# A change to a kernel

A Trainium2 kernel in raw Bass for eight cores. Each change is traced through the code before it is run; then its result is given, and at the end why.

## The inputs

From the reference program:

~~~python
D_MODEL = 2048
BATCH = 8
SEQ = 2048
DEPTH = 1
RET_HEADS = 4
RET_HEAD_DIM = 256
RET_WIDTH = RET_HEADS * RET_HEAD_DIM
RET_CHUNK = 128
RET_ROPE_THETA = 10000.0
MOBA_HEADS = 8
MOBA_HEAD_DIM = 128
MOBA_WIDTH = MOBA_HEADS * MOBA_HEAD_DIM
MOBA_BLOCK = 256
MOBA_TOPK = 3
MOBA_Q_CHUNK = 64
ROPE_THETA = 500000.0
ROT_DIM = MOBA_HEAD_DIM // 4
D_FF = 5632
CONV_WIDTH = 3
EPS = 1e-6
IN_SIZES = (RET_WIDTH, RET_WIDTH, RET_WIDTH, RET_WIDTH,
            MOBA_WIDTH, MOBA_WIDTH, MOBA_WIDTH,
            D_MODEL, D_MODEL)
IN_TOTAL = sum(IN_SIZES)
def setup_inputs(seed: int = 0) -> dict:
    key = jax.random.key(seed)
    ks = jax.random.split(key, 14)
    f32 = jnp.float32
    def normal(k, shape, scale):
        return jax.random.normal(k, shape, f32) * scale
    def gain(k, shape):
        return 1.0 + 0.05 * jax.random.normal(k, shape, f32)
    return {
        "x": jax.random.normal(ks[0], (BATCH, SEQ, D_MODEL), f32),
        "attn_norm_w": gain(ks[1], (DEPTH, D_MODEL)),
        "w_in": normal(ks[2], (DEPTH, D_MODEL, IN_TOTAL), D_MODEL ** -0.5),
        "ret_norm_w": gain(ks[3], (DEPTH, RET_WIDTH)),
        "w_ret_up": normal(ks[4], (DEPTH, RET_WIDTH, D_MODEL), RET_WIDTH ** -0.5),
        "w_moba_up": normal(ks[5], (DEPTH, MOBA_WIDTH, D_MODEL), MOBA_WIDTH ** -0.5),
        "w_out": normal(ks[6], (DEPTH, D_MODEL, D_MODEL), D_MODEL ** -0.5),
        "ffn_norm_w": gain(ks[7], (DEPTH, D_MODEL)),
        "w_ffn_up": normal(ks[8], (DEPTH, D_MODEL, 2 * D_FF), D_MODEL ** -0.5),
        "conv_w": normal(ks[9], (DEPTH, CONV_WIDTH, 2 * D_FF), CONV_WIDTH ** -0.5),
        "conv_b": normal(ks[10], (DEPTH, 2 * D_FF), 0.01),
        "w_ffn_down": normal(ks[11], (DEPTH, D_FF, D_MODEL), D_FF ** -0.5),
        "final_norm_w": gain(ks[12], (D_MODEL,)),
    }
~~~

## The kernel

This version passes the check below. Parts that the changes do not touch are left out, as marked.

~~~python
import math
from contextlib import ExitStack
import numpy as np
import ml_dtypes
import concourse.bass as bass
import concourse.mybir as mybir
from concourse.bass_utils import run_bass_kernel_spmd
F32 = mybir.dt.float32
BF16 = mybir.dt.bfloat16
AF = mybir.ActivationFunctionType
ALU = mybir.AluOpType
AX = mybir.AxisListType
S = 2048
D = 2048
NT = 16
KC = 16
DFF = 5632
NFF = 44
IN_TOTAL = 11264
OFF_RQ, OFF_RK, OFF_RV, OFF_RG, OFF_MQ, OFF_MK, OFF_MV, OFF_GR, OFF_GM = (
    0, 1024, 2048, 3072, 4096, 5120, 6144, 7168, 9216)
# ... lines 22 to 28 stand in the diff
        self.step = step
        self.n = 0
        self.counts = book.setdefault(name, {})
        self.final = book["final"]
    def mark(self, *event):
        self.n += self.step
        self.counts[event] = self.n
        return self.sem, self.step
    def also(self, *event):
        self.counts[event] = self.n
    def at(self, *event):
        return self.sem, (self.counts[event] if self.final else 1)
# ... lines 41 to 103 left out
def sb_size(shape, dtype):
    n = 4 if dtype is F32 else 2
    for d in shape[1:]:
        n *= d
    return (n + 63) // 64 * 64
def lay(nc, k, base, specs):
    for name, shape, dtype in specs:
        k.tile[name] = nc.alloc_sbuf_tensor_at(name, list(shape), dtype, offset=base)
        base += sb_size(shape, dtype)
    assert base <= 229344, base
    return base
def ring(name, n, shape, dtype):
    return [(f"{name}{i}", shape, dtype) for i in range(n)]
def place_tiles(nc, k):
# ... lines 118 to 134 left out
    lay(nc, k, h, [
        ("r_cos", [128, S], F32), ("r_sin", [128, S], F32), ("r_dt", [128, 4, 128], F32), ("r_zeta", [128, 4], F32),
        ("r_epsq", [128, 4, 512], F32), ("r_retw", [128, 8], F32), ("r_qT", [128, 2, S], BF16),
        ("r_kT", [128, 2, S], BF16), ("r_vT", [128, 2, S], BF16), ("r_kTok", [128, NT, 256], BF16),
# ... lines 139 to 157 stand in the diff
    k.psum_full = one("psum_full")
    k.act_out = one("act_out")
    k.dve_out = one("dve_out")
    k.w_in = [one(f"w_in{i}", 16) for i in range(NW)]
    k.const_in = one("const_in", 16)
    k.x_in = [one(f"x_in{i}", 16) for i in range(2)]
    k.swap_in = one("swap_in", 16)
    k.om_out = [one(f"om_out{i}", 16) for i in range(2)]
    k.or_out = one("or_out", 16)
# ... lines 167 to 183 stand in the diff
    for h in range(8):
        for what, off in (("mq", OFF_MQ), ("mk", OFF_MK), ("mv", OFF_MV)):
            plan.append(((what, h), d["w_in"], off + h * 128, KC))
    for h in range(4):
        for what, off in (("rq", OFF_RQ), ("rk", OFF_RK), ("rv", OFF_RV), ("rg", OFF_RG)):
# ... lines 189 to 198 left out
    k.w_plan = plan
    k.w_index = {key: i for i, (key, _, _, _) in enumerate(plan)}
def pe_weights(pe, k, *key):
    i = k.w_index[key]
    pe.wait_ge(*k.w_in[i % NW].at(*key))
    return k.tile[f"wring{i % NW}"]
def pe_norm(pe, k):
    ident = k.tile["ident"]
    pe.wait_ge(*k.const_in.at("base"))
    for t in range(NT):
        xn = k.tile[f"p_xn{t % 2}"]
        pe.wait_ge(*k.dve_out.at("p_xn", t))
        for half in range(2):
            bank = 2 * (t % 2) + half
            pv = k.ps[bank][:].bitcast(BF16)
            if t >= 2:
                pe.wait_ge(*k.act_out.at("p_hT", t - 2, half))
            for c8 in range(8):
                c = half * 8 + c8
                mm = pe.transpose(pv[:, c8 * 128:(c8 + 1) * 128], xn[:, c * 128:(c + 1) * 128], ident[:])
            mm.then_inc(*k.psum_full.mark("p_tr", t, half))
def pe_project(pe, k, wt, bank, j, acts, nk=KC):
    for kc in range(nk):
        mm = pe.matmul(k.ps[bank][:, :], wt[:, kc, :], acts[:, kc, j * 512:(j + 1) * 512],
                       start=(kc == 0), stop=(kc == nk - 1))
    return mm
def pe_moba_heads(pe, k, h):
    T, s = k.tile, h % 2
    for what in ("mq", "mk", "mv"):
        wt = pe_weights(pe, k, what, h)
# ... lines 229 to 243 left out
    for half in range(2):
        pv = k.ps[half][:].bitcast(BF16)
# ... lines 246 to 251 left out
    T, s = k.tile, h % 2
# ... lines 253 to 259 left out
        mm = pe.matmul(k.ps[2][:, t * 8:(t + 1) * 8], T[f"m_qT{s}"][:, t * 128:(t + 1) * 128], T[f"m_kmb{s}"][:, 0:8],
                       start=True, stop=True)
    mm.then_inc(*k.psum_full.mark("m_bscore", h))
def pe_moba_bias(pe, k, h):
    T = k.tile
# ... lines 265 to 276 left out
    T, s = k.tile, h % 2
    j, i = PAIRS[p]
    bank = 4 + p % 2
# ... lines 280 to 286 left out
    mm = pe.matmul(k.ps[bank][:, :], T["m_ind"][:, i // 2, :], T["m_biasT"][:, j * 512:(j + 1) * 512],
                   start=False, stop=not diag)
    if diag:
        mm = pe.matmul(k.ps[bank][:, :], T["ident"][:], T["m_cm"][:, i - 4 * j, :], start=False, stop=True)
    mm.then_inc(*k.psum_full.mark("m_S", h, p))
def pe_moba_att(pe, k, h):
    T, s = k.tile, h % 2
# ... lines 294 to 296 left out
    for p, (j, i) in enumerate(PAIRS):
# ... lines 298 to 303 left out
        E = T[f"m_E{p % 3}"]
        pe.matmul(k.ps[6][:, :], T[f"m_vtok{s}"][:, i, :], E[:], start=(i == 0), stop=last)
        mm = pe.matmul(k.ps[7][:, :], T["ones"][:], E[:], start=(i == 0), stop=last)
# ... lines 307 to 325 left out
        base = 2 * (j % 2)
# ... lines 327 to 337 left out
    T = k.tile
    for what, src in (("r_kTok", "r_kT"), ("r_vtok", "r_vT")):
# ... lines 340 to 354 left out
    T, st = k.tile, n % 2
    cs = slice(n * 128, (n + 1) * 128)
# ... lines 357 to 361 left out
        mm = pe.matmul(k.ps[st][:, 0:128], T["r_kT"][:, c, cs], T["r_qT"][:, c, cs], start=(c == 0), stop=(c == 1))
# ... lines 363 to 370 left out
def pe_ret_b(pe, k, h, n):
    T, st = k.tile, n % 2
    cs = slice(n * 128, (n + 1) * 128)
# ... lines 374 to 380 left out
    for ec in range(2):
        reg = k.ps[4 + st][:, ec * 128:(ec + 1) * 128]
        mm = pe.matmul(reg, T["r_vtok"][:, n, ec * 128:(ec + 1) * 128], T[f"r_PT{st}"][:], start=True, stop=(n == 0))
        if n > 0:
            for c in range(2):
                mm = pe.matmul(reg, T[f"r_Wb{st}"][:, c * 256 + ec * 128:c * 256 + (ec + 1) * 128], T["r_qT"][:, c, cs],
                               start=False, stop=(c == 1))
    mm.then_inc(*k.psum_full.mark("r_O", h, n))
def pe_ret(pe, k):
    T = k.tile
    pe.wait_ge(*k.act_out.at("end", "moba"))
    pe.wait_ge(*k.dve_out.at("end", "moba"))
    for h in range(4):
# ... lines 394 to 404 left out
        for j in range(4):
# ... lines 406 to 409 left out
            for c in range(2):
                mm = pe.matmul(k.ps[j][:, :], T["ones"][:], T["r_vT"][:, c, sl], start=(c == 0), stop=(c == 1))
            mm.then_inc(*k.psum_full.mark("r_ssq", h, j))
    k.psum_full.also("end", "ret")
def pe_merge(pe, k):
    T = k.tile
    pe.wait_ge(*k.act_out.at("end", "ret"))
    pe.wait_ge(*k.dve_out.at("end", "ret"))
    pe.wait_ge(*k.or_in.at("all"))
    pe.wait_ge(*k.om_in.at("all"))
    it = 0
    for c in range(KC):
        ws = [pe_weights(pe, k, what, c) for what in ("gr", "gm", "ru", "mu")]
        for j in range(4):
            base = 4 * (it % 2)
            if it >= 2:
                pe.wait_ge(*k.act_out.at("g_sg", it - 2))
                pe.wait_ge(*k.dve_out.at("g_tt", it - 2))
            pe_project(pe, k, ws[0], base, j, T["hT"])
            pe_project(pe, k, ws[1], base + 1, j, T["hT"]).then_inc(*k.psum_full.mark("g_gate", it))
            pe_project(pe, k, ws[2], base + 2, j, T["g_orA"], 8)
            pe_project(pe, k, ws[3], base + 3, j, T["g_omA"], 8).then_inc(*k.psum_full.mark("g_up", it))
            it += 1
# ... lines 433 to 494 stand in the diff
    pe_ret(pe, k)
    pe_merge(pe, k)
    pe_out(pe, k)
    pe_ffn_up(pe, k)
    pe_ffn_down(pe, k)
def act_rms(act, k, pre, t, xt, junk):
    ss, sd = k.tile[f"{pre}_ss"], k.tile[f"{pre}_sd"]
    act.activation(out=junk[:], in_=xt[:], func=AF.Square, accum_out=ss[:, t:t + 1]).then_inc(
        *k.act_out.mark(f"{pre}_ss", t))
    act.wait_ge(*k.act_out.at(f"{pre}_ss", t))
    act.activation(out=sd[:, t:t + 1], in_=ss[:, t:t + 1], func=AF.Sqrt, scale=1.0 / D,
                   bias=k.tile["epst"][:, 0:1]).then_inc(*k.act_out.mark(f"{pre}_sd", t))
def act_norm(act, k):
    T = k.tile
    act.wait_ge(*k.dve_out.at("eps"))
    for t in range(NT):
        act.wait_ge(*k.x_in[t % 2].at(t))
        act_rms(act, k, "p", t, T[f"p_xt{t % 2}"], T["p_junk"])
        for half in range(2):
            pv = k.ps[2 * (t % 2) + half][:].bitcast(BF16)
# ... lines 515 to 520 left out
    T, s = k.tile, h % 2
    for what, dst in (("mq", f"m_qT{s}"), ("mk", f"m_kT{s}")):
# ... lines 523 to 538 left out
    T = k.tile
# ... lines 540 to 564 left out
def act_ret(act, k):
    T = k.tile
# ... lines 567 to 571 left out
    for h in range(4):
        for what, dst, func in (("rv", "r_vT", AF.Copy), ("rg", "r_gs", AF.Silu)):
# ... lines 574 to 585 left out
        for n in range(NT):
# ... lines 587 to 591 left out
            act.activation(out=T["r_oraw"][:, :, n * 128:(n + 1) * 128],
                           in_=k.ps[4 + n % 2][:, 0:256].rearrange("p (c n) -> p c n", n=128), func=AF.Copy).then_inc(
# ... lines 594 to 600 left out
def act_merge(act, k):
    T = k.tile
    act.wait_ge(*k.psum_full.at("end", "ret"))
    act.wait_ge(*k.dve_out.at("end", "ret"))
    act.wait_ge(*k.or_out.at("all"))
    for it in range(4 * KC):
# ... lines 607 to 670 stand in the diff
    act_ret(act, k)
    act_merge(act, k)
    act_out_stage(act, k)
    act_ffn_up(act, k)
    act_final(act, k)
def dve_rstd(dve, k, pre, t, xt, wbc, out, *done):
    sd, rstd = k.tile[f"{pre}_sd"], k.tile[f"{pre}_rstd"]
    dve.wait_ge(*k.act_out.at(f"{pre}_sd", t))
    dve.reciprocal(rstd[:, t:t + 1], sd[:, t:t + 1]).then_inc(*k.dve_out.mark(f"{pre}_rstd", t))
    dve.wait_ge(*k.dve_out.at(f"{pre}_rstd", t))
    return dve.scalar_tensor_tensor(out=out[:], in0=xt[:], scalar=rstd[:, t:t + 1], in1=wbc[:], op0=ALU.mult,
                                    op1=ALU.mult)
def dve_norm(dve, k):
    T = k.tile
# ... lines 685 to 695 left out
    T, s = k.tile, h % 2
    rr, rp = T["m_rr"], T["m_rp"]
    for what, dst in (("mq", f"m_qT{s}"), ("mk", f"m_kT{s}")):
# ... lines 699 to 720 left out
    for half in range(2):
# ... lines 722 to 726 left out
    T = k.tile
# ... lines 728 to 754 left out
    T, s = k.tile, h % 2
# ... lines 756 to 767 left out
    T = k.tile
# ... lines 769 to 784 left out
    T = k.tile
# ... lines 786 to 804 left out
def dve_ret(dve, k):
    T = k.tile
# ... lines 807 to 812 left out
    for h in range(4):
# ... lines 814 to 847 left out
        for j in range(4):
# ... lines 849 to 857 left out
            for ec in range(2):
                ch = h * 2 + ec
                dve.scalar_tensor_tensor(out=T[f"r_tmp{ec}"][:], in0=T["r_oraw"][:, ec, sl],
                                         scalar=T["r_retw"][:, ch:ch + 1], in1=T["r_nrm"][:], op0=ALU.mult,
                                         op1=ALU.mult).then_inc(*k.dve_out.mark("r_normed", h, j, ec))
                dve.wait_ge(*k.dve_out.at("r_normed", h, j, ec))
                dve.tensor_tensor(out=T["r_kT"][:, ec, sl], in0=T[f"r_tmp{ec}"][:], in1=T["r_gs"][:, ec, sl],
                                  op=ALU.mult).then_inc(*k.dve_out.mark("r_or_half", h, j, ec))
            k.dve_out.also("r_or", h, j)
    k.dve_out.also("end", "ret")
def dve_merge(dve, k):
    T = k.tile
    dve.wait_ge(*k.psum_full.at("end", "ret"))
    dve.wait_ge(*k.act_out.at("end", "ret"))
    dve.wait_ge(*k.or_out.at("all"))
    for c in range(KC):
        mc = T[f"g_mgc{c % 2}"]
        for j in range(4):
            it = 4 * c + j
# ... lines 877 to 956 stand in the diff
    dve_ret(dve, k)
    dve_merge(dve, k)
# ... lines 959 to 965 stand in the diff
        if i >= NW:
            pool.wait_ge(*k.psum_full.at("used", *k.w_plan[i - NW][0]))
# ... lines 968 to 996 stand in the diff
def sp_norm(sp, k):
    d = k.dram
    sp_const(sp, k, (("ident", d["c_ident"]), ("ones", d["c_ones"]),
# ... lines 1000 to 1003 left out
        sp.dma_start(out=k.tile[f"p_xt{t % 2}"][:], in_=d["x"][t * 128:(t + 1) * 128, :]).then_inc(
            *k.x_in[t % 2].mark(t))
def sp_moba(sp, k):
    T, d = k.tile, k.dram
# ... lines 1008 to 1014 left out
        for what in ("mq", "mk"):
# ... lines 1016 to 1022 left out
        sp.dma_start(out=k.om[h * 128:(h + 1) * 128, :], in_=T[f"m_oout{h % 2}"][:]).then_inc(*k.om_out[h % 2].mark(h))
# ... lines 1024 to 1027 left out
    T, d = k.tile, k.dram
# ... lines 1029 to 1041 left out
def sp_merge(sp, k):
    T = k.tile
    sp.wait_ge(*k.psum_full.at("end", "ret"))
    sp.wait_ge(*k.act_out.at("end", "ret"))
    sp.wait_ge(*k.dve_out.at("end", "ret"))
    sp.wait_ge(*k.or_out.at("all"))
# ... lines 1048 to 1137 stand in the diff
    sp_ret(sp, k)
    sp_merge(sp, k)
# ... lines 1140 to 1146 stand in the diff
    k = Kern()
    k.dram = {}
    def din(name, shape, dt=F32):
        k.dram[name] = nc.dram_tensor(name, list(shape), dt, kind="ExternalInput").ap()
# ... lines 1151 to 1166 left out
    k.dram["out"] = nc.dram_tensor("out", [S, D], F32, kind="ExternalOutput").ap()
    def scratch(name, shape, dt):
        return nc.dram_tensor(name, list(shape), dt, kind="Internal").ap()
    k.om = scratch("scr_om", [1024, S], BF16)
    k.oret = scratch("scr_or", [1024, S], BF16)
# ... lines 1172 to 1178 stand in the diff
        place_tiles(nc, k)
        place_signals(nc, k, stack, book)
        pe_program(nc.tensor, k)
        act_program(nc.scalar, k)
# ... lines 1183 to 1210 left out
def kernel(**inputs):
# ... lines 1212 to 1215 left out
    for b in range(8):
        mm = dict(shared)
# ... lines 1218 to 1221 left out
~~~

## The check

Each version is built for the chip and then run in the instruction-level simulator with its race detector on. The run must end, and the outputs must be finite and agree with the reference within bounds. A version can fail by a data race, a semaphore race, a deadlock, NaN or inf, wrong values, a read of memory that it has not written, or a refusal by the build. The simulator fills memory that was never written with NaN and refuses most reads of bytes that still belong to an earlier tile.

## Change 1, to the kernel above

~~~diff
--- before.py
+++ after.py
@@ -22,7 +22,7 @@
 EPS = 1e-6
 NEG = -30000.0
 SCALE = 128.0 ** -0.5
-NW = 8
+NW = 6
 class Signal:
     def __init__(self, nc, stack, book, name, step=1):
         self.sem = stack.enter_context(nc.semaphore(name))
@@ -139,19 +139,27 @@
         ("r_vtok", [128, NT, 256], BF16), ("r_gs", [128, 2, S], BF16), ("r_oraw", [128, 2, S], F32)]
         + ring("r_tmp", 4, [128, 512], F32) + [("r_W", [128, 512], F32)] + ring("r_Wb", 2, [128, 512], BF16)
         + ring("r_PT", 2, [128, 128], BF16) + [("r_nrm", [128, 512], F32)])
-    lay(nc, k, h, [("g_orA", [128, 8, S], BF16), ("g_omA", [128, 8, S], BF16)] + ring("g_sg", 4, [128, 512], F32)
-        + ring("g_tt", 4, [128, 512], F32) + ring("g_mgc", 2, [128, S], BF16))
-    h2 = lay(nc, k, a, [("h2T", [128, KC, S], BF16)])
-    lay(nc, k, h2, [("o_wout", [128, KC, D], BF16), ("o_wbc", [128, D], F32)] + ring("o_mgt", 2, [128, KC * 128], BF16)
-        + ring("o_xb", 2, [128, D], F32) + [("o_xn", [128, D], BF16), ("o_ss", [128, NT], F32),
-                                            ("o_sd", [128, NT], F32), ("o_rstd", [128, NT], F32)])
-    lay(nc, k, h2, [("f_convw", [128, 3 * 88], F32), ("f_convb", [128, 88], F32)]
-        + ring("f_ua", 2, [128, S + 2], F32) + ring("f_ub", 2, [128, S + 2], F32) + ring("f_ya", 2, [128, S], F32)
-        + ring("f_yb", 2, [128, S], F32) + ring("f_g", 2, [128, S], BF16))
-    lay(nc, k, a, ring("d_wd", 2, [128, NFF, 512], BF16) + ring("d_gtt", 3, [128, NFF * 128], BF16)
-        + ring("d_x2q", 3, [128, 512], F32) + ring("d_x3q", 2, [128, 512], F32))
-    lay(nc, k, a, [("e_wbc", [128, D], F32)] + ring("e_x3t", 2, [128, D], F32) + ring("e_ot", 2, [128, D], F32) + [
-        ("e_junk", [128, D], BF16), ("e_ss", [128, NT], F32), ("e_sd", [128, NT], F32), ("e_rstd", [128, NT], F32)])
+    b = lay(nc, k, h, [("g_orA", [128, 8, S], BF16), ("g_omA", [128, 8, S], BF16)])
+    g = lay(nc, k, b, ring("g_sg", 4, [128, 512], F32))
+    w = lay(nc, k, g, ring("g_mgc", 2, [128, S], BF16))
+    m = lay(nc, k, w, [("o_wout0", [128, KC, 512], BF16), ("o_wout1", [128, KC, 512], BF16)])
+    lay(nc, k, m, [("o_mgt0", [128, 14 * 128], BF16), ("o_mgt1", [128, 14 * 128], BF16)])
+    lay(nc, k, a, [("h2T", [128, KC, S], BF16)])
+    lay(nc, k, h, [("o_wout2", [128, KC, 512], BF16), ("o_wout3", [128, KC, 512], BF16)]
+        + ring("o_xb", 3, [128, D], F32) + [("o_wbc", [128, D], F32)])
+    lay(nc, k, b, [("o_xn", [128, D], BF16), ("o_mgt2", [128, 14 * 128], BF16), ("o_ss", [128, NT], F32),
+                   ("o_sd", [128, NT], F32), ("o_rstd", [128, NT], F32)])
+    f = lay(nc, k, h, [("f_ua", [128, S + 2], F32), ("f_ub", [128, S + 2], F32)] + ring("f_ya", 3, [128, 512], F32)
+            + ring("f_yb", 3, [128, 512], F32) + [("f_convw", [128, 3 * 88], F32), ("f_convb", [128, 88], F32)])
+    f = lay(nc, k, f, ring("f_g", 2, [128, S], BF16) + ring("d_gtt", 3, [128, NFF * 128], BF16))
+    top = 229344 - sb_size([128, NFF, 512], BF16)
+    lay(nc, k, f, ring("d_xq", 2, [128, 512], F32))
+    lay(nc, k, top, [("d_wd0", [128, NFF, 512], BF16)])
+    x = lay(nc, k, a, [("d_wd1", [128, NFF, 512], BF16), ("d_wd2", [128, NFF, 512], BF16)])
+    lay(nc, k, x, [("d_xq2", [128, 512], F32), ("d_xq3", [128, 512], F32)])
+    lay(nc, k, a, ring("e_xr", 3, [128, D], F32) + [
+        ("e_wbc", [128, D], F32), ("e_junk", [128, D], BF16), ("e_ss", [128, NT], F32), ("e_sd", [128, NT], F32),
+        ("e_rstd", [128, NT], F32)])
 def place_signals(nc, k, stack, book):
     def one(name, step=1):
         return Signal(nc, stack, book, name, step)
@@ -167,17 +175,17 @@
     k.or_in = one("or_in", 16)
     k.om_in = one("om_in", 16)
     k.mg_out = [one(f"mg_out{i}", 16) for i in range(2)]
-    k.wout_in = one("wout_in", 16)
-    k.mgt_in = [one(f"mgt_in{i}", 16) for i in range(2)]
-    k.xb_in = [one(f"xb_in{i}", 16) for i in range(2)]
-    k.x2_out = [one(f"x2_out{i}", 16) for i in range(2)]
+    k.wout_in = [one(f"wout_in{i}", 16) for i in range(4)]
+    k.mgt_in = [one(f"mgt_in{i}", 16) for i in range(3)]
+    k.xb_in = [one(f"xb_in{i}", 16) for i in range(3)]
+    k.x2_out = [one(f"x2_out{i}", 16) for i in range(3)]
     k.gt_out = [one(f"gt_out{i}", 16) for i in range(2)]
-    k.wd_in = [one(f"wd_in{i}", 16) for i in range(2)]
+    k.wd_in = [one(f"wd_in{i}", 16) for i in range(3)]
     k.gtt_in = [one(f"gtt_in{i}", 16) for i in range(3)]
-    k.x2q_in = [one(f"x2q_in{i}", 16) for i in range(3)]
-    k.x3_out = [one(f"x3_out{i}", 16) for i in range(2)]
-    k.x3_in = [one(f"x3_in{i}", 16) for i in range(2)]
-    k.y_out = [one(f"y_out{i}", 16) for i in range(2)]
+    k.xq_in = [one(f"xq_in{i}", 16) for i in range(4)]
+    k.x3_out = [one(f"x3_out{i}", 16) for i in range(4)]
+    k.xr_in = [one(f"xr_in{i}", 16) for i in range(3)]
+    k.y_out = [one(f"y_out{i}", 16) for i in range(3)]
 def weight_plan(k):
     d = k.dram
     plan = []
@@ -433,62 +441,96 @@
         for what in ("gr", "gm", "ru", "mu"):
             k.psum_full.also("used", what, c)
     k.psum_full.also("end", "merge")
+OUT_ORDER = [(t, cg) for cg in range(4) for t in range(3)] + [(t, cg) for t in range(3, NT) for cg in range(4)]
+OUT_PLACE = {tc: n for n, tc in enumerate(OUT_ORDER)}
+def pe_out_tr(pe, k, t):
+    T = k.tile
+    pe.wait_ge(*k.dve_out.at("o_xn", t))
+    for half in range(2):
+        bank = 4 + 2 * (t % 2) + half
+        pv = k.ps[bank][:].bitcast(BF16)
+        if t >= 2:
+            pe.wait_ge(*k.act_out.at("o_h2T", t - 2, half))
+        for c8 in range(8):
+            c = half * 8 + c8
+            mm = pe.transpose(pv[:, c8 * 128:(c8 + 1) * 128], T["o_xn"][:, c * 128:(c + 1) * 128], T["ident"][:])
+        mm.then_inc(*k.psum_full.mark("o_tr", t, half))
 def pe_out(pe, k):
     T = k.tile
     pe.wait_ge(*k.act_out.at("end", "merge"))
-    pe.wait_ge(*k.dve_out.at("end", "merge"))
-    pe.wait_ge(*k.wout_in.at("all"))
-    for t in range(NT):
-        s = t % 2
-        pe.wait_ge(*k.mgt_in[s].at(t))
-        for cg in range(4):
-            if t >= 1:
-                pe.wait_ge(*k.dve_out.at("o_x2", t - 1, cg))
-            for kc in range(KC):
-                mm = pe.matmul(k.ps[cg][:, :], T[f"o_mgt{s}"][:, kc * 128:(kc + 1) * 128],
-                               T["o_wout"][:, kc, cg * 512:(cg + 1) * 512], start=(kc == 0), stop=(kc == KC - 1))
-            mm.then_inc(*k.psum_full.mark("o_mm", t, cg))
-        pe.wait_ge(*k.dve_out.at("o_xn", t))
-        for half in range(2):
-            bank = 4 + 2 * s + half
-            pv = k.ps[bank][:].bitcast(BF16)
-            if t >= 2:
-                pe.wait_ge(*k.act_out.at("o_h2T", t - 2, half))
-            for c8 in range(8):
-                c = half * 8 + c8
-                mm = pe.transpose(pv[:, c8 * 128:(c8 + 1) * 128], T["o_xn"][:, c * 128:(c + 1) * 128], T["ident"][:])
-            mm.then_inc(*k.psum_full.mark("o_tr", t, half))
+    for n, (t, cg) in enumerate(OUT_ORDER):
+        bank = n % 4
+        if n < 4:
+            pe.wait_ge(*k.dve_out.at("g_tt", 4 * KC - 2))
+        else:
+            pe.wait_ge(*k.dve_out.at("o_x2", *OUT_ORDER[n - 4]))
+        pe.wait_ge(*k.wout_in[cg].at("all"))
+        pe.wait_ge(*k.mgt_in[t % 3].at(t))
+        if n == 0:
+            pe.wait_ge(*k.dve_out.at("g_mg", 4 * (KC - 1) - 1))
+        for kc in range(KC):
+            if kc < 14:
+                lhsT = T[f"o_mgt{t % 3}"][:, kc * 128:(kc + 1) * 128]
+            else:
+                lhsT = T[f"g_mgc{kc % 2}"][:, t * 128:(t + 1) * 128]
+            if n == 0 and kc == 15:
+                pe.wait_ge(*k.dve_out.at("end", "merge"))
+            mm = pe.matmul(k.ps[bank][:, :], lhsT, T[f"o_wout{cg}"][:, kc, :], start=(kc == 0), stop=(kc == KC - 1))
+        mm.then_inc(*k.psum_full.mark("o_mm", t, cg))
+        if (t, cg) == (2, 3):
+            pe_out_tr(pe, k, 0)
+        elif t == 3 and cg == 1:
+            pe_out_tr(pe, k, 1)
+        elif t == 3 and cg == 3:
+            pe_out_tr(pe, k, 2)
+        elif t >= 4 and cg == 2:
+            pe_out_tr(pe, k, t - 1)
     k.psum_full.also("end", "out")
 def pe_ffn_up(pe, k):
     T = k.tile
-    pe.wait_ge(*k.act_out.at("end", "out"))
-    pe.wait_ge(*k.dve_out.at("end", "out"))
-    g = 0
     for c in range(NFF):
-        for what in ("fa", "fb"):
-            wt = pe_weights(pe, k, what, c)
-            for j in range(4):
+        wa, wb = pe_weights(pe, k, "fa", c), pe_weights(pe, k, "fb", c)
+        for j in range(4):
+            for ab, wt in enumerate((wa, wb)):
+                g = 8 * c + 2 * j + ab
+                if c == 0 and ab == 0:
+                    pe.wait_ge(*k.act_out.at("o_h2T", 4 * j + 3, 1))
                 if g >= 8:
                     pe.wait_ge(*k.act_out.at("f_y", g - 8))
+                elif g < 4:
+                    pe.wait_ge(*k.dve_out.at("o_x2", *OUT_ORDER[60 + g]))
+                else:
+                    pe.wait_ge(*k.act_out.at("o_h2T", 14 + (g - 4) // 2, g % 2))
                 pe_project(pe, k, wt, g % 8, j, T["h2T"]).then_inc(*k.psum_full.mark("f_up", g))
-                g += 1
-            k.psum_full.also("used", what, c)
+            if c == 0 and j == 0:
+                pe_out_tr(pe, k, NT - 1)
+        k.psum_full.also("used", "fa", c)
+        k.psum_full.also("used", "fb", c)
     k.psum_full.also("end", "ffn_up")
-SEQ7 = [(q, t) for q in range(4) for t in range(NT)]
+SEQ7 = [(q, t) for q in range(2) for t in range(NT)] + [(q, t) for t in range(NT) for q in (2, 3)]
+WD_OF = (0, 1, 2, 0)
+def gtt_load(n):
+    return n if n < 2 * NT else 2 * NT + (n - 2 * NT) // 2
 def pe_ffn_down(pe, k):
     T = k.tile
-    pe.wait_ge(*k.act_out.at("end", "ffn_up"))
     for n, (q, t) in enumerate(SEQ7):
+        g = gtt_load(n)
         if t == 0:
-            pe.wait_ge(*k.wd_in[q % 2].at(q))
-        pe.wait_ge(*k.gtt_in[n % 3].at(n))
-        if n >= 8:
+            pe.wait_ge(*k.wd_in[WD_OF[q]].at(q))
+        pe.wait_ge(*k.gtt_in[g % 3].at(g))
+        if n < 8:
+            pe.wait_ge(*k.act_out.at("f_y", 8 * NFF - 8 + n))
+        else:
             pe.wait_ge(*k.dve_out.at("d_x3", n - 8))
         for kc in range(NFF):
-            mm = pe.matmul(k.ps[n % 8][:, :], T[f"d_gtt{n % 3}"][:, kc * 128:(kc + 1) * 128], T[f"d_wd{q % 2}"][:, kc, :],
-                           start=(kc == 0), stop=(kc == NFF - 1))
+            if g < 3 and kc >= NFF - 2:
+                if n == 0:
+                    pe.wait_ge(*k.dve_out.at("f_g", kc, 3))
+                lhsT = T[f"f_g{kc % 2}"][:, t * 128:(t + 1) * 128]
+            else:
+                lhsT = T[f"d_gtt{g % 3}"][:, kc * 128:(kc + 1) * 128]
+            mm = pe.matmul(k.ps[n % 8][:, :], lhsT, T[f"d_wd{WD_OF[q]}"][:, kc, :], start=(kc == 0), stop=(kc == NFF - 1))
         mm.then_inc(*k.psum_full.mark("d_mm", n))
-    k.psum_full.also("end", "ffn_down")
 def pe_program(pe, k):
     pe_norm(pe, k)
     pe_moba(pe, k)
@@ -607,64 +649,67 @@
         base, k2 = 4 * (it % 2), 2 * (it % 2)
         act.wait_ge(*k.psum_full.at("g_gate", it))
         if it >= 2:
-            act.wait_ge(*k.dve_out.at("g_tt", it - 2))
+            act.wait_ge(*k.dve_out.at("g_mg", it - 2))
         for i in range(2):
             a = act.activation(out=T[f"g_sg{k2 + i}"][:], in_=k.ps[base + i][:, :], func=AF.Sigmoid)
         a.then_inc(*k.act_out.mark("g_sg", it))
     k.act_out.also("end", "merge")
+def act_out_tr(act, k, t):
+    for half in range(2):
+        act.wait_ge(*k.psum_full.at("o_tr", t, half))
+        act.activation(out=k.tile["h2T"][:, half * 8:(half + 1) * 8, t * 128:(t + 1) * 128],
+                       in_=k.ps[4 + 2 * (t % 2) + half][:].bitcast(BF16).rearrange("p (c n) -> p c n", n=128),
+                       func=AF.Copy).then_inc(*k.act_out.mark("o_h2T", t, half))
 def act_out_stage(act, k):
     T = k.tile
     act.wait_ge(*k.psum_full.at("end", "merge"))
     act.wait_ge(*k.dve_out.at("end", "merge"))
-    act.wait_ge(*k.mg_out[0].at("all"))
-    act.wait_ge(*k.mg_out[1].at("all"))
     for t in range(NT):
-        s = t % 2
-        for cg in range(4):
-            act.wait_ge(*k.dve_out.at("o_x2", t, cg))
+        act.wait_ge(*k.dve_out.at("o_x2", t, 3))
         if t >= 1:
             act.wait_ge(*k.psum_full.at("o_tr", t - 1, 1))
-        act_rms(act, k, "o", t, T[f"o_xb{s}"], T["o_xn"])
-        for half in range(2):
-            act.wait_ge(*k.psum_full.at("o_tr", t, half))
-            act.activation(out=T["h2T"][:, half * 8:(half + 1) * 8, t * 128:(t + 1) * 128],
-                           in_=k.ps[4 + 2 * s + half][:].bitcast(BF16).rearrange("p (c n) -> p c n", n=128),
-                           func=AF.Copy).then_inc(*k.act_out.mark("o_h2T", t, half))
-    k.act_out.also("end", "out")
+        act_rms(act, k, "o", t, T[f"o_xb{t % 3}"], T["o_xn"])
+        if t < NT - 1:
+            act_out_tr(act, k, t)
 def act_ffn_up(act, k):
     T = k.tile
     act.wait_ge(*k.psum_full.at("end", "out"))
-    act.wait_ge(*k.dve_out.at("end", "out"))
-    act.wait_ge(*k.x2_out[0].at("all"))
-    act.wait_ge(*k.x2_out[1].at("all"))
     act.wait_ge(*k.const_in.at("ffn"))
-    g = 0
     for c in range(NFF):
-        s = c % 2
-        for ab in range(2):
-            chn = ab * NFF + c
-            u, y = T[f"f_u{'ab'[ab]}{s}"], T[f"f_y{'ab'[ab]}{s}"]
-            if c >= 2:
-                act.wait_ge(*k.dve_out.at("f_tap", c - 2, ab, 0))
-                act.wait_ge(*k.dve_out.at("f_g", c - 2))
-            for j in range(4):
+        for j in range(4):
+            n = 4 * c + j
+            for ab in range(2):
+                g = 8 * c + 2 * j + ab
+                chn = ab * NFF + c
+                u, y = T["f_u" + "ab"[ab]], T[f"f_y{'ab'[ab]}{n % 3}"]
                 act.wait_ge(*k.psum_full.at("f_up", g))
+                if c >= 1:
+                    act.wait_ge(*k.dve_out.at("f_tap", c - 1, min(j + 1, 3), ab, 0))
+                elif j == 0:
+                    act.wait_ge(*k.dve_out.at("f_halo"))
                 act.activation(out=u[:, 2 + j * 512:2 + (j + 1) * 512], in_=k.ps[g % 8][:, :], func=AF.Copy).then_inc(
                     *k.act_out.mark("f_u", g))
-                act.activation(out=y[:, j * 512:(j + 1) * 512], in_=k.ps[g % 8][:, :], func=AF.Identity,
+                if n >= 3:
+                    act.wait_ge(*k.dve_out.at("f_g", (n - 3) // 4, (n - 3) % 4))
+                act.activation(out=y[:], in_=k.ps[g % 8][:, :], func=AF.Identity,
                                scale=T["f_convw"][:, 2 * 88 + chn:2 * 88 + chn + 1],
                                bias=T["f_convb"][:, chn:chn + 1]).then_inc(*k.act_out.mark("f_y", g))
-                g += 1
-        act.wait_ge(*k.dve_out.at("f_tap", c, 0, 0))
-        act.activation(out=T[f"f_ya{s}"][:], in_=T[f"f_ya{s}"][:], func=AF.Silu).then_inc(*k.act_out.mark("f_silu", c))
+            if n == 0:
+                act_out_tr(act, k, NT - 1)
+            else:
+                act_silu(act, k, n - 1)
+    act_silu(act, k, 4 * NFF - 1)
     k.act_out.also("end", "ffn_up")
+def act_silu(act, k, n):
+    y = k.tile[f"f_ya{n % 3}"]
+    act.wait_ge(*k.dve_out.at("f_tap", n // 4, n % 4, 0, 0))
+    act.activation(out=y[:], in_=y[:], func=AF.Silu).then_inc(*k.act_out.mark("f_silu", n // 4, n % 4))
 def act_final(act, k):
     T = k.tile
-    act.wait_ge(*k.psum_full.at("end", "ffn_down"))
-    act.wait_ge(*k.dve_out.at("end", "ffn_down"))
+    act.wait_ge(*k.psum_full.at("d_mm", 2 * NT - 1))
     for t in range(NT):
-        act.wait_ge(*k.x3_in[t % 2].at(t))
-        act_rms(act, k, "e", t, T[f"e_x3t{t % 2}"], T["e_junk"])
+        act.wait_ge(*k.dve_out.at("d_x3", 2 * NT + 2 * t + 1))
+        act_rms(act, k, "e", t, T[f"e_xr{t % 3}"], T["e_junk"])
 def act_program(act, k):
     act_norm(act, k)
     act_moba(act, k)
@@ -877,80 +922,86 @@
             base, k2 = 4 * (it % 2), 2 * (it % 2)
             dve.wait_ge(*k.psum_full.at("g_up", it))
             dve.wait_ge(*k.act_out.at("g_sg", it))
-            if it >= 2:
-                dve.wait_ge(*k.dve_out.at("g_mg", it - 2))
             for i in range(2):
-                a = dve.tensor_tensor(out=T[f"g_tt{k2 + i}"][:], in0=k.ps[base + 2 + i][:, :], in1=T[f"g_sg{k2 + i}"][:],
-                                      op=ALU.mult)
+                sg = T[f"g_sg{k2 + i}"]
+                a = dve.tensor_tensor(out=sg[:], in0=k.ps[base + 2 + i][:, :], in1=sg[:], op=ALU.mult)
             a.then_inc(*k.dve_out.mark("g_tt", it))
             dve.wait_ge(*k.dve_out.at("g_tt", it))
             if c >= 2 and j == 0:
                 dve.wait_ge(*k.mg_out[c % 2].at(c - 2))
-            dve.tensor_tensor(out=mc[:, j * 512:(j + 1) * 512], in0=T[f"g_tt{k2}"][:], in1=T[f"g_tt{k2 + 1}"][:],
+            dve.tensor_tensor(out=mc[:, j * 512:(j + 1) * 512], in0=T[f"g_sg{k2}"][:], in1=T[f"g_sg{k2 + 1}"][:],
                               op=ALU.add).then_inc(*k.dve_out.mark("g_mg", it))
     k.dve_out.also("end", "merge")
 def dve_out_stage(dve, k):
     T = k.tile
-    dve.wait_ge(*k.const_in.at("out"))
-    for t in range(NT):
-        s = t % 2
-        xb = T[f"o_xb{s}"]
-        dve.wait_ge(*k.xb_in[s].at(t))
-        for cg in range(4):
-            dve.wait_ge(*k.psum_full.at("o_mm", t, cg))
-            dve.tensor_tensor(out=xb[:, cg * 512:(cg + 1) * 512], in0=k.ps[cg][:, :], in1=xb[:, cg * 512:(cg + 1) * 512],
-                              op=ALU.add).then_inc(*k.dve_out.mark("o_x2", t, cg))
-        dve.wait_ge(*k.dve_out.at("o_x2", t, 3))
-        dve_rstd(dve, k, "o", t, xb, T["o_wbc"], T["o_xn"]).then_inc(*k.dve_out.mark("o_xn", t))
-    k.dve_out.also("end", "out")
+    for n, (t, cg) in enumerate(OUT_ORDER):
+        xb = T[f"o_xb{t % 3}"]
+        cs = slice(cg * 512, (cg + 1) * 512)
+        dve.wait_ge(*k.xb_in[t % 3].at(t))
+        dve.wait_ge(*k.psum_full.at("o_mm", t, cg))
+        dve.tensor_tensor(out=xb[:, cs], in0=k.ps[n % 4][:, :], in1=xb[:, cs], op=ALU.add).then_inc(
+            *k.dve_out.mark("o_x2", t, cg))
+        normed = {(2, 3): [0, 1], (3, 1): [2]}.get((t, cg), [t] if t >= 3 and cg == 3 else [])
+        for done in normed:
+            if done == 0:
+                dve.wait_ge(*k.const_in.at("out"))
+            dve_rstd(dve, k, "o", done, T[f"o_xb{done % 3}"], T["o_wbc"], T["o_xn"]).then_inc(
+                *k.dve_out.mark("o_xn", done))
 def dve_ffn_up(dve, k):
     T = k.tile
-    dve.wait_ge(*k.act_out.at("end", "out"))
-    dve.wait_ge(*k.x2_out[0].at("all"))
-    dve.wait_ge(*k.x2_out[1].at("all"))
+    dve.wait_ge(*k.psum_full.at("end", "out"))
     dve.wait_ge(*k.const_in.at("ffn"))
     for ab in "ab":
-        for s in range(2):
-            dve.memset(T[f"f_u{ab}{s}"][:, 0:2], 0.0).then_inc(*k.dve_out.mark("f_halo", ab, s))
-    dve.wait_ge(*k.dve_out.at("f_halo", "b", 1))
+        dve.memset(T["f_u" + ab][:, 0:2], 0.0).then_inc(*k.dve_out.mark("f_halo_" + ab))
+    k.dve_out.also("f_halo")
+    dve.wait_ge(*k.dve_out.at("f_halo"))
+    for s in range(3):
+        dve.wait_ge(*k.x2_out[s].at("all"))
     for c in range(NFF):
-        s = c % 2
-        for ab in range(2):
-            chn = ab * NFF + c
-            u, y = T[f"f_u{'ab'[ab]}{s}"], T[f"f_y{'ab'[ab]}{s}"]
-            dve.wait_ge(*k.act_out.at("f_y", 8 * c + 4 * ab + 3))
-            for tap in (1, 0):
-                off = tap
-                if tap == 0:
-                    dve.wait_ge(*k.dve_out.at("f_tap", c, ab, 1))
-                dve.scalar_tensor_tensor(out=y[:], in0=u[:, off:off + S], scalar=T["f_convw"][:, tap * 88 + chn:tap * 88 + chn + 1],
-                                         in1=y[:], op0=ALU.mult, op1=ALU.add).then_inc(
-                    *k.dve_out.mark("f_tap", c, ab, tap))
-        dve.wait_ge(*k.act_out.at("f_silu", c))
-        dve.wait_ge(*k.dve_out.at("f_tap", c, 1, 0))
-        if c >= 2:
-            dve.wait_ge(*k.gt_out[s].at(c - 2))
-        dve.tensor_tensor(out=T[f"f_g{s}"][:], in0=T[f"f_ya{s}"][:], in1=T[f"f_yb{s}"][:], op=ALU.mult).then_inc(
-            *k.dve_out.mark("f_g", c))
+        for j in range(4):
+            n = 4 * c + j
+            for ab in range(2):
+                chn = ab * NFF + c
+                u, y = T["f_u" + "ab"[ab]], T[f"f_y{'ab'[ab]}{n % 3}"]
+                dve.wait_ge(*k.act_out.at("f_y", 8 * c + 2 * j + ab))
+                for tap in (1, 0):
+                    if tap == 0:
+                        dve.wait_ge(*k.dve_out.at("f_tap", c, j, ab, 1))
+                    dve.scalar_tensor_tensor(out=y[:], in0=u[:, j * 512 + tap:j * 512 + tap + 512],
+                                             scalar=T["f_convw"][:, tap * 88 + chn:tap * 88 + chn + 1], in1=y[:],
+                                             op0=ALU.mult, op1=ALU.add).then_inc(
+                        *k.dve_out.mark("f_tap", c, j, ab, tap))
+            if n >= 1:
+                dve_gate(dve, k, n - 1)
+    dve_gate(dve, k, 4 * NFF - 1)
     k.dve_out.also("end", "ffn_up")
+def dve_gate(dve, k, n):
+    T, c, j = k.tile, n // 4, n % 4
+    dve.wait_ge(*k.act_out.at("f_silu", c, j))
+    dve.wait_ge(*k.dve_out.at("f_tap", c, j, 1, 0))
+    if c >= 2 and j == 0:
+        dve.wait_ge(*k.gt_out[c % 2].at(c - 2))
+    dve.tensor_tensor(out=T[f"f_g{c % 2}"][:, j * 512:(j + 1) * 512], in0=T[f"f_ya{n % 3}"][:], in1=T[f"f_yb{n % 3}"][:],
+                      op=ALU.mult).then_inc(*k.dve_out.mark("f_g", c, j))
 def dve_ffn_down(dve, k):
     T = k.tile
-    for n in range(len(SEQ7)):
+    for n, (q, t) in enumerate(SEQ7):
         dve.wait_ge(*k.psum_full.at("d_mm", n))
-        dve.wait_ge(*k.x2q_in[n % 3].at(n))
-        if n >= 2:
-            dve.wait_ge(*k.x3_out[n % 2].at(n - 2))
-        dve.tensor_tensor(out=T[f"d_x3q{n % 2}"][:], in0=k.ps[n % 8][:, :], in1=T[f"d_x2q{n % 3}"][:],
-                          op=ALU.add).then_inc(*k.dve_out.mark("d_x3", n))
-    k.dve_out.also("end", "ffn_down")
-def dve_final(dve, k):
-    T = k.tile
-    dve.wait_ge(*k.const_in.at("final"))
-    for t in range(NT):
-        s = t % 2
-        if t >= 2:
-            dve.wait_ge(*k.y_out[s].at(t - 2))
-        dve_rstd(dve, k, "e", t, T[f"e_x3t{s}"], T["e_wbc"], T[f"e_ot{s}"]).then_inc(*k.dve_out.mark("e_ot", t))
+        if q < 2:
+            xq = T[f"d_xq{n % 4}"]
+            dve.wait_ge(*k.xq_in[n % 4].at(n))
+            dve.tensor_tensor(out=xq[:], in0=k.ps[n % 8][:, :], in1=xq[:], op=ALU.add).then_inc(
+                *k.dve_out.mark("d_x3", n))
+            continue
+        xr = T[f"e_xr{t % 3}"]
+        cs = slice(q * 512, (q + 1) * 512)
+        dve.wait_ge(*k.xr_in[t % 3].at(t))
+        dve.tensor_tensor(out=xr[:, cs], in0=k.ps[n % 8][:, :], in1=xr[:, cs], op=ALU.add).then_inc(
+            *k.dve_out.mark("d_x3", n))
+        if q == 3:
+            if t == 0:
+                dve.wait_ge(*k.const_in.at("final"))
+            dve_rstd(dve, k, "e", t, xr, T["e_wbc"], xr).then_inc(*k.dve_out.mark("e_y", t))
 def dve_program(dve, k):
     dve_norm(dve, k)
     dve_moba(dve, k)
@@ -959,7 +1010,6 @@
     dve_out_stage(dve, k)
     dve_ffn_up(dve, k)
     dve_ffn_down(dve, k)
-    dve_final(dve, k)
 def pool_ring(pool, k, lo, hi):
     for i in range(lo, hi):
         key, src, col0, nk = k.w_plan[i]
@@ -968,29 +1018,50 @@
         pool.dma_start(out=k.tile[f"wring{i % NW}"][:, 0:nk, :],
                        in_=src[0:nk * 128, col0:col0 + 128].rearrange("(kc p) n -> p kc n", p=128)).then_inc(
             *k.w_in[i % NW].mark(*key))
+def pool_wout(pool, k, cg):
+    for kq in range(4):
+        pool.dma_start(out=k.tile[f"o_wout{cg}"][:, kq * 4:(kq + 1) * 4, :],
+                       in_=k.dram["w_out"][kq * 512:(kq + 1) * 512, cg * 512:(cg + 1) * 512].rearrange(
+                           "(kc p) n -> p kc n", p=128)).then_inc(*k.wout_in[cg].mark("all"))
+def pool_wd(pool, k, q, lo, hi):
+    for kc in range(lo, hi):
+        pool.dma_start(out=k.tile[f"d_wd{WD_OF[q]}"][:, kc, :],
+                       in_=k.dram["w_ffn_down"][kc * 128:(kc + 1) * 128, q * 512:(q + 1) * 512]).then_inc(
+            *k.wd_in[WD_OF[q]].mark(q))
 def pool_program(pool, k):
-    T, d = k.tile, k.dram
-    n_attn = 8 * 3 + 4 * 8 + KC * 4
-    pool_ring(pool, k, 0, n_attn)
+    first_merge = 8 * 3 + 4 * 8
+    n_attn = first_merge + KC * 4
+    pool_ring(pool, k, 0, first_merge + 16)
+    pool.wait_ge(*k.psum_full.at("end", "ret"))
+    pool.wait_ge(*k.act_out.at("end", "ret"))
+    pool.wait_ge(*k.dve_out.at("end", "ret"))
+    pool_wout(pool, k, 0)
+    pool_ring(pool, k, first_merge + 16, first_merge + 24)
+    pool_wout(pool, k, 1)
+    pool_ring(pool, k, first_merge + 24, n_attn)
     pool.wait_ge(*k.psum_full.at("end", "merge"))
-    pool.wait_ge(*k.dve_out.at("end", "merge"))
-    pool.wait_ge(*k.mg_out[0].at("all"))
-    pool.wait_ge(*k.mg_out[1].at("all"))
-    for kc in range(KC):
-        pool.dma_start(out=T["o_wout"][:, kc, :], in_=d["w_out"][kc * 128:(kc + 1) * 128, :],
-                       max_dma_last_dim=4096).then_inc(*k.wout_in.mark("all"))
-    pool_ring(pool, k, n_attn, len(k.w_plan))
+    pool_wout(pool, k, 2)
+    pool_wout(pool, k, 3)
+    pool_ring(pool, k, n_attn, n_attn + NW)
+    pool.wait_ge(*k.psum_full.at("end", "out"))
+    for c in range(NFF):
+        if 2 * c + 2 + NW <= 2 * NFF:
+            pool_ring(pool, k, n_attn + NW + 2 * c, n_attn + NW + 2 * c + 2)
+        else:
+            pool.wait_ge(*k.psum_full.at("used", "fb", c - 3))
+        pool_wd(pool, k, 0, c, c + 1)
     pool.wait_ge(*k.psum_full.at("end", "ffn_up"))
-    pool.wait_ge(*k.dve_out.at("end", "ffn_up"))
-    pool.wait_ge(*k.gt_out[0].at("all"))
-    pool.wait_ge(*k.gt_out[1].at("all"))
-    for q in range(4):
-        if q >= 2:
-            pool.wait_ge(*k.psum_full.at("d_mm", (q - 1) * NT - 1))
-        for kc in range(NFF):
-            pool.dma_start(out=T[f"d_wd{q % 2}"][:, kc, :],
-                           in_=d["w_ffn_down"][kc * 128:(kc + 1) * 128, q * 512:(q + 1) * 512]).then_inc(
-                *k.wd_in[q % 2].mark(q))
+    for n in range(16):
+        if n == 8:
+            pool.wait_ge(*k.act_out.at("end", "ffn_up"))
+            pool.wait_ge(*k.dve_out.at("end", "ffn_up"))
+        if n >= 1:
+            pool.wait_ge(*k.psum_full.at("d_mm", n - 1))
+        q, part = 1 + n // 8, n % 8
+        pool_wd(pool, k, q, NFF * part // 8, NFF * (part + 1) // 8)
+    for n in range(16):
+        pool.wait_ge(*k.psum_full.at("d_mm", NT - 1 + n // 2))
+        pool_wd(pool, k, 3, NFF * n // 16, NFF * (n + 1) // 16)
 def sp_const(sp, k, pairs, event):
     for tile, src in pairs:
         sp.dma_start(out=k.tile[tile][:], in_=src).then_inc(*k.const_in.mark(event))
@@ -1048,90 +1119,108 @@
     for c in range(8):
         sp.dma_start(out=T["g_orA"][:, c, :], in_=k.oret[c * 128:(c + 1) * 128, :]).then_inc(*k.or_in.mark("all"))
         sp.dma_start(out=T["g_omA"][:, c, :], in_=k.om[c * 128:(c + 1) * 128, :]).then_inc(*k.om_in.mark("all"))
-    for c in range(KC):
+    for c in range(KC - 2):
         sp.wait_ge(*k.dve_out.at("g_mg", 4 * c + 3))
         sp.dma_start(out=k.mg[:, :, c * 128:(c + 1) * 128].rearrange("t p n -> p t n"),
                      in_=T[f"g_mgc{c % 2}"][:, :].rearrange("p (t n) -> p t n", n=128)).then_inc(*k.mg_out[c % 2].mark(c))
-        k.mg_out[c % 2].also("all")
+    sp.wait_ge(*k.mg_out[0].at(KC - 4))
+    sp.wait_ge(*k.mg_out[1].at(KC - 3))
 def sp_out(sp, k):
     T, d = k.tile, k.dram
+    def load_mg(t):
+        if t >= 3:
+            sp.wait_ge(*k.psum_full.at("o_mm", t - 3, 3))
+        sp.dma_start(out=T[f"o_mgt{t % 3}"][:], in_=k.mg[t][:, 0:14 * 128]).then_inc(*k.mgt_in[t % 3].mark(t))
+    def load_x(t):
+        if t >= 3:
+            sp.wait_ge(*k.dve_out.at("o_xn", t - 3))
+            sp.wait_ge(*k.x2_out[t % 3].at(t - 3))
+        sp.dma_start(out=T[f"o_xb{t % 3}"][:], in_=d["x"][t * 128:(t + 1) * 128, :]).then_inc(*k.xb_in[t % 3].mark(t))
+    load_mg(0)
+    load_mg(1)
     sp.wait_ge(*k.psum_full.at("end", "merge"))
+    load_x(0)
+    load_x(1)
+    load_x(2)
+    sp.wait_ge(*k.act_out.at("end", "merge"))
     sp.wait_ge(*k.dve_out.at("end", "merge"))
-    sp.wait_ge(*k.mg_out[0].at("all"))
-    sp.wait_ge(*k.mg_out[1].at("all"))
+    load_mg(2)
     sp_const(sp, k, (("o_wbc", d["ffn_norm_w"].partition_broadcast(128)),), "out")
-    def loads(t):
-        s = t % 2
-        if t >= 2:
-            sp.wait_ge(*k.psum_full.at("o_mm", t - 2, 3))
-        sp.dma_start(out=T[f"o_mgt{s}"][:], in_=k.mg[t]).then_inc(*k.mgt_in[s].mark(t))
-        if t >= 2:
-            sp.wait_ge(*k.dve_out.at("o_xn", t - 2))
-            sp.wait_ge(*k.x2_out[s].at(t - 2))
-        sp.dma_start(out=T[f"o_xb{s}"][:], in_=d["x"][t * 128:(t + 1) * 128, :]).then_inc(*k.xb_in[s].mark(t))
-    loads(0)
     for t in range(NT):
-        if t + 1 < NT:
-            loads(t + 1)
         sp.wait_ge(*k.dve_out.at("o_x2", t, 3))
-        sp.dma_start(out=k.x2[t * 128:(t + 1) * 128, :], in_=T[f"o_xb{t % 2}"][:]).then_inc(*k.x2_out[t % 2].mark(t))
-        k.x2_out[t % 2].also("all")
+        sp.dma_start(out=k.x2[t * 128:(t + 1) * 128, :], in_=T[f"o_xb{t % 3}"][:]).then_inc(*k.x2_out[t % 3].mark(t))
+        k.x2_out[t % 3].also("all")
+        if t + 3 < NT:
+            load_mg(t + 3)
+            load_x(t + 3)
 def sp_ffn_up(sp, k):
     T, d = k.tile, k.dram
     sp.wait_ge(*k.psum_full.at("end", "out"))
-    sp.wait_ge(*k.act_out.at("end", "out"))
-    sp.wait_ge(*k.x2_out[0].at("all"))
-    sp.wait_ge(*k.x2_out[1].at("all"))
     sp_const(sp, k, (("f_convw", d["convw_t"]), ("f_convb", d["convb_t"])), "ffn")
     for c in range(NFF):
-        sp.wait_ge(*k.dve_out.at("f_g", c))
+        if c == NFF - 2:
+            for t in range(3):
+                sp.wait_ge(*k.gt_out[0].at(NFF - 4))
+                sp.wait_ge(*k.gt_out[1].at(NFF - 3))
+                sp.dma_start(out=T[f"d_gtt{t}"][:, 0:(NFF - 2) * 128], in_=k.gt[t][:, 0:(NFF - 2) * 128]).then_inc(
+                    *k.gtt_in[t].mark(t))
+        sp.wait_ge(*k.dve_out.at("f_g", c, 3))
         sp.dma_start(out=k.gt[:, :, c * 128:(c + 1) * 128].rearrange("t p n -> p t n"),
                      in_=T[f"f_g{c % 2}"][:, :].rearrange("p (t n) -> p t n", n=128)).then_inc(*k.gt_out[c % 2].mark(c))
         k.gt_out[c % 2].also("all")
 def sp_ffn_down(sp, k):
-    T = k.tile
+    T, d = k.tile, k.dram
     sp.wait_ge(*k.psum_full.at("end", "ffn_up"))
+    sp.wait_ge(*k.act_out.at("end", "ffn_up"))
     sp.wait_ge(*k.dve_out.at("end", "ffn_up"))
     sp.wait_ge(*k.gt_out[0].at("all"))
     sp.wait_ge(*k.gt_out[1].at("all"))
-    def loads(n):
+    def load_gt(g):
+        t = g % NT
+        done = g - 3 if g - 3 < 2 * NT else 2 * NT + 2 * (g - 3 - 2 * NT) + 1
+        sp.wait_ge(*k.psum_full.at("d_mm", done))
+        sp.dma_start(out=T[f"d_gtt{g % 3}"][:], in_=k.gt[t]).then_inc(*k.gtt_in[g % 3].mark(g))
+    def load_xq(n):
         q, t = SEQ7[n]
-        s = n % 3
-        if n >= 3:
-            sp.wait_ge(*k.psum_full.at("d_mm", n - 3))
-            sp.wait_ge(*k.dve_out.at("d_x3", n - 3))
-        sp.dma_start(out=T[f"d_gtt{s}"][:], in_=k.gt[t]).then_inc(*k.gtt_in[s].mark(n))
-        sp.dma_start(out=T[f"d_x2q{s}"][:], in_=k.x2[t * 128:(t + 1) * 128, q * 512:(q + 1) * 512]).then_inc(
-            *k.x2q_in[s].mark(n))
-    loads(0)
-    loads(1)
-    for n, (q, t) in enumerate(SEQ7):
-        if n + 2 < len(SEQ7):
-            loads(n + 2)
+        if n >= 4:
+            sp.wait_ge(*k.x3_out[n % 4].at(n - 4))
+        sp.dma_start(out=T[f"d_xq{n % 4}"][:], in_=k.x2[t * 128:(t + 1) * 128, q * 512:(q + 1) * 512]).then_inc(
+            *k.xq_in[n % 4].mark(n))
+    def load_xr(t):
+        if t >= 3:
+            sp.wait_ge(*k.y_out[t % 3].at(t - 3))
+        xr = T[f"e_xr{t % 3}"]
+        sp.dma_start(out=xr[:, 0:1024], in_=k.x3[t * 128:(t + 1) * 128, :]).then_inc(*k.xr_in[t % 3].mark(t))
+        sp.dma_start(out=xr[:, 1024:2048], in_=k.x2[t * 128:(t + 1) * 128, 1024:2048]).then_inc(*k.xr_in[t % 3].mark(t))
+    load_xq(0)
+    load_xq(1)
+    for n in range(2 * NT):
+        q, t = SEQ7[n]
+        if n >= 1 and n + 2 < 2 * NT + 2:
+            load_gt(n + 2)
+        if n + 2 < 2 * NT:
+            load_xq(n + 2)
         sp.wait_ge(*k.dve_out.at("d_x3", n))
-        sp.dma_start(out=k.x3[t * 128:(t + 1) * 128, q * 512:(q + 1) * 512], in_=T[f"d_x3q{n % 2}"][:]).then_inc(
-            *k.x3_out[n % 2].mark(n))
-        k.x3_out[n % 2].also("all")
-def sp_final(sp, k):
-    T, d = k.tile, k.dram
-    sp.wait_ge(*k.psum_full.at("end", "ffn_down"))
-    sp.wait_ge(*k.dve_out.at("end", "ffn_down"))
-    sp.wait_ge(*k.x3_out[0].at("all"))
-    sp.wait_ge(*k.x3_out[1].at("all"))
+        sp.dma_start(out=k.x3[t * 128:(t + 1) * 128, q * 512:(q + 1) * 512], in_=T[f"d_xq{n % 4}"][:]).then_inc(
+            *k.x3_out[n % 4].mark(n))
+        k.x3_out[n % 4].also("all")
+    sp.wait_ge(*k.psum_full.at("d_mm", 2 * NT - 1))
     sp_const(sp, k, (("e_wbc", d["final_norm_w"].partition_broadcast(128)),), "final")
-    def load(t):
-        if t >= 2:
-            sp.wait_ge(*k.dve_out.at("e_ot", t - 2))
-        sp.dma_start(out=T[f"e_x3t{t % 2}"][:], in_=k.x3[t * 128:(t + 1) * 128, :]).then_inc(*k.x3_in[t % 2].mark(t))
-    load(0)
+    for s in range(4):
+        sp.wait_ge(*k.x3_out[s].at("all"))
+    load_xr(0)
+    load_xr(1)
+    load_xr(2)
     for t in range(NT):
-        if t + 1 < NT:
-            load(t + 1)
-        sp.wait_ge(*k.dve_out.at("e_ot", t))
-        sp.dma_start(out=d["out"][t * 128:(t + 1) * 128, :], in_=T[f"e_ot{t % 2}"][:]).then_inc(*k.y_out[t % 2].mark(t))
-        k.y_out[t % 2].also("all")
-    sp.wait_ge(*k.y_out[0].at("all"))
-    sp.wait_ge(*k.y_out[1].at("all"))
+        if t + 2 < NT:
+            load_gt(2 * NT + t + 2)
+        sp.wait_ge(*k.dve_out.at("e_y", t))
+        sp.dma_start(out=d["out"][t * 128:(t + 1) * 128, :], in_=T[f"e_xr{t % 3}"][:]).then_inc(*k.y_out[t % 3].mark(t))
+        k.y_out[t % 3].also("all")
+        if t + 3 < NT:
+            load_xr(t + 3)
+    for s in range(3):
+        sp.wait_ge(*k.y_out[s].at("all"))
 def sp_program(sp, k):
     sp_norm(sp, k)
     sp_moba(sp, k)
@@ -1140,7 +1229,6 @@
     sp_out(sp, k)
     sp_ffn_up(sp, k)
     sp_ffn_down(sp, k)
-    sp_final(sp, k)
 def build_nc(book):
     consts, _ = _get_consts()
     nc = bass.Bass("TRN2", target_bir_lowering=False)
@@ -1172,7 +1260,7 @@
     k.mg = scratch("scr_mg", [NT, 128, KC * 128], BF16)
     k.x2 = scratch("scr_x2", [S, D], F32)
     k.gt = scratch("scr_gt", [NT, 128, NFF * 128], BF16)
-    k.x3 = scratch("scr_x3", [S, D], F32)
+    k.x3 = scratch("scr_x3", [S, 1024], F32)
     weight_plan(k)
     with ExitStack() as stack:
         k.ps = [stack.enter_context(nc.psum_tensor(f"ps{i}", [128, 512], F32)) for i in range(8)]
~~~

### Trace

1. Hunks in order.
   - `NW = 8` becomes 6.
   - The merge, out, FFN, down and final tiles get new bases (`b`, `g`, `w`, `m`, `f`, `x`, `top`).
   - Signals are re-counted: `wout_in` x4, `mgt_in`/`xb_in`/`x2_out` x3, `wd_in` x3, `xq_in`/`x3_out` x4, `xr_in`/`y_out` x3.
   - PE: `OUT_ORDER`, deferred `pe_out_tr`, interleaved fa/fb, `SEQ7` with a joint tail.
   - ACT: `g_sg` waits `g_mg`; chunked conv; delayed silu.
   - DVE: product in place in `g_sg`; chunked taps; final norm fused into the down stage.
   - Pool: early `o_wout0/1`, `d_wd0` streamed during FFN-up.
   - SP: merged chunks 14 and 15 stay in SBUF; `x3` is 1024 wide.

2. Layout, offsets from `h`. Retention ends at 107136. `g_orA`/`g_omA` 0–65536, `g_sg` 65536–73728, `g_mgc` 73728–81920, `o_wout0/1` 81920–114688, `o_mgt0/1` to 121856. `o_wout2/3` 0–32768, `o_xb` 32768–57344, `o_wbc` to 65536. `o_xn` 65536–69632, `o_mgt2` to 73216, statistics to 73408, so `g_mgc` is clear of them. `f_ua/f_ub` 0–16512, y rings to 28800, conv constants to 30272, `f_g` to 38464, `d_gtt` to 72256, `d_xq0/1` to 76352. With `hT` of 65536 bytes between `a` and `h` (those lines are left out), `d_wd2` ends at 24576 and `d_xq2/3` at 28672, below `f_g`. `lay` bounds `h` by 229344−121856 = 107488, so `top` = 184288 is at least `h`+76800, above `d_xq1`. The absolute value of `a` is left out; the ring shrinks by 8192 bytes.

3. Does a six-slot ring starve the merge? Entry 6 of the merge waits on entry 0, used at the end of c=0; c=0 needs entries 0–3, and 4–5 are already loadable. Entry 15 waits on entry 9, used at the end of c=2, which needs only 8–11. It stalls but progresses. Pool then waits `end ret` on three engines before `pool_wout(0)` overwrites `r_oraw` and its neighbours. Whether retention waits for the last `m_oout` store is in left-out lines.

4. In-place merge: ACT refills `g_sg` after `dve_out.at("g_mg", it - 2)`, the last reader of that pair. DVE waits `g_tt` before the add. That closes the missing `g_tt` tiles.

5. Merged chunks. SP stores c=0..13 and waits `mg_out[0].at(12)` and `mg_out[1].at(13)` before loading 14·128 columns of `mg`. PE takes kc 14 from `g_mgc0` after `g_mg` 59 (c=14, j=3), and kc 15 from `g_mgc1` after `end merge`. Columns `t*128` match what the store would have placed there. No later out-stage tile covers 73728–81920.

6. Loads into old operands: `load_x(0..2)` and `o_wout2/3` replace `g_omA`/`g_orA` after psum `end merge`, when PE, their only reader, is done. `load_mg(2)` lands on `g_sg` after ACT's and DVE's `end merge`. `o_xn` as ACT's junk also follows DVE's end.

7. Out order by hand: n=0..11 covers t=0..2, with (0,3) at n=9 and (2,3) at n=11. DVE at (2,3) normalises 0, then 1. Can that block? `o_sd` 1 needs `o_tr(0,1)`; PE issues it straight after (2,3) and needs only `o_xn` 0. Norm 2 at (3,1) needs `o_tr(1,1)`, issued by PE after (3,1), whose `mgt` 3 and `xb` 3 SP loaded at its t=0 on `o_xn` 0. Middle t=8: `o_sd` 8 needs `o_tr(7,1)`, after (8,2). Last: tr(14) follows (15,2). No cycle appears.

8. Banks: the first four matmuls wait `g_tt` 62, the last user of banks 0–3; transposes use 4–7 after `end merge`. In FFN-up, g=0..3 wait `OUT_ORDER[60+g]`. Tr(15) in banks 6 and 7 waits `o_h2T` 13. g=4,5 wait `o_h2T(14,·)` and g=6,7 wait `o_h2T(15,·)`. ACT evacuates tr(15) after g=0,1; PE issues it after g=1, so both sides meet. The h2T columns read at j are covered by `o_h2T(4j+3,1)`.

9. Single-buffered `f_ua`: chunk j reads `u[512j .. 512j+512]`, including two values of chunk j−1. ACT overwrites chunk j of the next channel only after tap 0 of `min(j + 1, 3)`, which covers that halo. Columns 0–1 stay zero and ACT waits `f_halo`.

10. The y ring of three: at n, ACT waits `f_g` n−3, which DVE issues in its iteration n−2 and which needs silu n−3, issued by ACT at n−2. Last trip: silu 175 follows the loop, then `dve_gate(175)`. The order is acyclic. `f_g0` covers part of `o_xb0`; DVE's waits on every `x2_out[s].at("all")` precede it.

11. Early gated loads: before storing c=42, SP waits `gt_out` 40 and 41 and loads columns for c=0..41. PE takes kc 42/43 of g=0,1,2 from `f_g0/1` after `f_g(kc,3)`. `d_gtt` replaces `o_xb`/`o_xn`, whose last readers precede by thousands of ordered steps: tr(15) and the x2 stores.

12. Down weights. `d_wd0` is loaded after psum `end out`, when wout and mgt readers are finished. `d_wd1` enters h2T after `end ffn_up`. `d_wd2` at n=8 waits ACT's and DVE's ends. q=3 reloads `d_wd0` after d_mm 15; `wd_in[0]` counts 44·16 then 88·16.

13. Gated ring: g=34 waits d_mm 31 and g=35 waits d_mm 33, both last uses of g−3. SP issues g=34 before waiting `e_y` 0, so n=36 is fed.

14. Fused final: `e_xr`, `e_wbc` and `e_junk` lie within `d_wd1`, free at d_mm 31, which SP and ACT both wait for. `load_xr` follows all `x3_out`; two marks make `xr_in` count both halves. ACT waits `d_x3` 32+2t+1, DVE waits `e_sd`, and the slot returns on `y_out`. The exact in-place output is elementwise. x3's columns stay below 1024.

15. Semaphores with several DMAs in flight are waited at the total. The Trainium skill's DMA page says only the full count shows that data landed, and those waits are for full counts. `const_in` events "out", "ffn", "final" are issued after the earlier waits were passed.

16. Weighing: no fault was found. The riskiest access is the reuse of single `f_ua/f_ub`, closed by `f_tap", c - 1, min(j + 1, 3), ab, 0`. Left-out base and retention waits leave some doubt. Forecast: it should pass.

Verdict before the run: it passes the check (chance of passing: 85 in 100).

### Result

The version passed the check.

## Why change 1 passed

A near version failed with a data race:

~~~text
RaceCondition: Single-core race (core 0)
READ(h2T_127) without proper synchronization with prior op WRITE(h2T_127) which is Activation instruction #940, but this READ is only synchronized with Activation instructions through #939.
Prior Instruction I-24084 : ACT Activation out=[dt.bfloat16@h2T_127_set+18304:[[32768, 128], [2048, 8], [1, 128]]] in=[dt.bfloat16@ps7_set:[[1024, 128], [1, 1024]], 0, 1, 0] func=ActivationFunctionType.Copy  update:S[act_out]++1
[cut]
~~~

From that version to this one:

~~~diff
--- before.py
+++ after.py
@@ -494,5 +494,5 @@
             for ab, wt in enumerate((wa, wb)):
                 g = 8 * c + 2 * j + ab
-                if c == 0 and ab == 0 and j < 3:
+                if c == 0 and ab == 0:
                     pe.wait_ge(*k.act_out.at("o_h2T", 4 * j + 3, 1))
                 if g >= 8:
~~~

The place where the near version breaks is the first FFN-up pass over `h2T`. ACT now evacuates the last transpose only after g=0 and g=1 (chunk j=0 of both channels), through `act_out_tr(act, k, NT - 1)`, while PE is already projecting c=0. At j=3 PE reads columns 1536–2047 of all sixteen kc, so tile 15 must be complete in both halves.

The bank waits alone do not give that. For g=6 (j=3, ab=0), `pe.wait_ge(*k.act_out.at("o_h2T", 14 + (g - 4) // 2, g % 2))` yields `o_h2T`(15,0); only g=7 waits for (15,1). Half 1 holds kc 8–15, which g=6 also reads. `pe.wait_ge(*k.act_out.at("o_h2T", 4 * j + 3, 1))` under `if c == 0 and ab == 0:` supplies (15,1) before g=6.

The near version adds `and j < 3` and so drops exactly that wait. Its message shows the unsynchronized write as an ACT Copy from ps7, which is bank 4+2·1+1, the odd-t half-1 bank. The read is ordered through #939, but the write is #940. #939 is likely the half-0 copy and the reader likely the g=6 matmul, since the print is cut. The deciding rule comes from the message and the code: a read must be synchronized with the last write it covers, and being synchronized only through the write before it is not enough.

The trace in hindsight. The forecast was right. Step 8 decided it: it lists g=6,7 on `o_h2T(15,·)` and says the columns read at j "are covered by `o_h2T(4j+3,1)`", the line that the near version lacks at j=3. It did not spell out that g=6 alone gets only half 0 from its bank wait, and step 16 ranked `f_ua/f_ub` as the riskiest access instead.



Steps 2 and 3 rested partly on left-out lines: the base `a`, the place of `hT`, and the last `m_oout` store. The pass settles these for the simulator's check; a chip run is not run.

To carry over. When a transpose's evacuation is moved into the next stage, check for each first reader that its waits cover every half of the tile it reads, and do not count a wait that only frees a PSUM bank as covering the data.
